# A change to a kernel

A Trainium2 kernel in raw Bass. Each change is traced through the code before it is run; then its result is given, and at the end why.

## The inputs

From the reference program:

~~~python
D_MODEL = 1024
BATCH = 1
SEQ = 256
DEPTH = 1
D_MIX = D_MODEL
HEAD_DIM = 64
MLSTM_HEADS = (D_MIX // 2) // HEAD_DIM
MOBA_HEADS = (D_MIX // 2) // HEAD_DIM
MLSTM_WIDTH = MLSTM_HEADS * HEAD_DIM
MOBA_WIDTH = MOBA_HEADS * HEAD_DIM
MLSTM_CHUNK = 128
CONV_WIDTH = 4
MOBA_BLOCK = 256
MOBA_TOPK = 3
MOBA_Q_CHUNK = 64
N_EXPERTS = 32
TOP_K = 4
D_FF = D_MODEL
SWIGLU_LIMIT = 7.0
SWIGLU_ALPHA = 1.702
PLE_DIM = 256
RMS_EPS = 1e-6
PROJ_COLS = 4 * MLSTM_WIDTH + 2 * MLSTM_HEADS + 3 * MOBA_WIDTH
kernel_name = "hymba_mlstm_moba_moe_block"
_drawn_inputs = setup_inputs
def setup_inputs(seed: int = 0) -> dict:
    key = jax.random.key(seed)
    ks = jax.random.split(key, 24)
    L = DEPTH
    def nrm(k, shape, scale):
        return jax.random.normal(k, shape, jnp.float32) * scale
    return {
        "x": nrm(ks[0], (BATCH, SEQ, D_MODEL), 1.0),
        "p": nrm(ks[1], (DEPTH, BATCH, SEQ, PLE_DIM), 1.0),
        "mix_norm_g": 1.0 + nrm(ks[2], (L, D_MODEL), 0.02),
        "w_in": nrm(ks[3], (L, D_MODEL, PROJ_COLS), D_MODEL ** -0.5),
        "conv_w": nrm(ks[4], (L, CONV_WIDTH, 2 * MLSTM_WIDTH), CONV_WIDTH ** -0.5),
        "conv_b": nrm(ks[5], (L, 2 * MLSTM_WIDTH), 0.02),
        "igate_b": nrm(ks[6], (L, MLSTM_HEADS), 0.1),
        "fgate_b": jnp.linspace(3.0, 6.0, MLSTM_HEADS, dtype=jnp.float32) + nrm(ks[7], (L, MLSTM_HEADS), 0.1),
        "mlstm_head_g": 1.0 + nrm(ks[8], (L, MLSTM_HEADS, HEAD_DIM), 0.02),
        "q_norm_g": 1.0 + nrm(ks[9], (L, HEAD_DIM), 0.02),
        "k_norm_g": 1.0 + nrm(ks[10], (L, HEAD_DIM), 0.02),
        "w_out": nrm(ks[11], (L, D_MIX, D_MODEL), D_MIX ** -0.5),
        "ffn_norm_g": 1.0 + nrm(ks[12], (L, D_MODEL), 0.02),
        "w_router": nrm(ks[13], (L, D_MODEL, N_EXPERTS), D_MODEL ** -0.5),
        "b_router": nrm(ks[14], (L, N_EXPERTS), 0.01),
        "w_gate_up": nrm(ks[15], (L, N_EXPERTS, D_MODEL, 2 * D_FF), D_MODEL ** -0.5),
        "b_gate_up": nrm(ks[16], (L, N_EXPERTS, 2 * D_FF), 0.02),
        "w_down": nrm(ks[17], (L, N_EXPERTS, D_FF, D_MODEL), D_FF ** -0.5),
        "b_down": nrm(ks[18], (L, N_EXPERTS, D_MODEL), 0.02),
        "ple_norm_g": 1.0 + nrm(ks[19], (L, D_MODEL), 0.02),
        "w_ple_gate": nrm(ks[20], (L, D_MODEL, D_MODEL), D_MODEL ** -0.5),
        "w_ple_proj": nrm(ks[21], (L, PLE_DIM, D_MODEL), PLE_DIM ** -0.5),
    }
def setup_inputs(seed=0):
    import zlib
    import numpy as np
    out = dict(_drawn_inputs(seed))
    spreads = {}
    factors = {'igate_b': 64.0,
     'q_norm_g': 4.822,
     'b_gate_up': 5.928,
     'b_down': 6.833,
     'ple_norm_g': 46.166}
    for name, (base, spread) in spreads.items():
        noise = np.random.default_rng([zlib.crc32(name.encode()), seed]).standard_normal(out[name].shape)
        drawn = base * np.exp(spread * noise) if base else spread * noise
        out[name] = __import__('jax').numpy.asarray(drawn.astype(out[name].dtype))
    for name, factor in factors.items():
        out[name] = (out[name] * factor).astype(out[name].dtype)
    return out
~~~

## The kernel

This version passes the check below. Parts that the changes do not touch are left out, as marked.

~~~python
from contextlib import ExitStack
import concourse.bass as bass
from concourse import mybir
F32 = mybir.dt.float32
I32 = mybir.dt.int32
U32 = mybir.dt.uint32
ALU = mybir.AluOpType
ACT = mybir.ActivationFunctionType
AX = mybir.AxisListType
P = 128
EPS = 1e-6
LIMIT = 7.0
ALPHA = 1.702
TOP_K = 4
MASKED = -1.0e30
RING = 10
SLOTS = 64
def hybrid_layer(nc, x, p, mix_norm_g, w_in, conv_w, conv_b, igate_b, fgate_b, mlstm_head_g, q_norm_g,
                 k_norm_g, w_out, ffn_norm_g, w_router, b_router, w_gate_up, b_gate_up, w_down, b_down,
                 ple_norm_g, w_ple_gate, w_ple_proj, out):
    S, D = x.shape[1:]
    H, DH = mlstm_head_g.shape[1:]
    E = w_router.shape[2]
    PLE = p.shape[3]
    K = D // P
# ... lines 26 to 28 left out
    PAIRS = E // 2
    NB = 512
    HALVES = D // NB
# ... lines 32 to 38 left out
    MOE0 = 9
    PRE_SLOT = [0, 1, 2, 3, 4, 5, 0, 1, 2]
    MOE_SLOT = [3, 4, 5, 6, 0, 1, 7, 2, 8, 9]
    LATE = 16 * 7
    GATE_STEPS = 10
    POST = 7
    CONSTS = 15
# ... lines 46 to 51 stand in the diff
    TRI = P + S
    ROWS = 10
    QUADS = TT * HALVES
    ROUNDS = PAIRS + 1
    assert S == 2 * P and D == 2 * NB and W == NB and 2 * DH == P and PLE == 2 * P and E == 32
    assert RING == len(MOE_SLOT)
    UP0, UP1, DOWN0, DOWN1 = [(0, 0, c) for c in range(4)], [(0, 1, c) for c in range(4)], [(1, 0, 0), (1, 0, 1)], [(1, 1, 0), (1, 1, 1)]
    STREAM = UP0 + UP1[0:1] + DOWN0 + UP1[1:4] + DOWN1
    LAST_STREAM = UP0 + UP1 + DOWN0 + DOWN1
    CHUNKS = [(pair,) + part for pair in range(PAIRS) for part in (LAST_STREAM if pair == PAIRS - 1 else STREAM)]
    assert len(CHUNKS) == PER_PASS
    AT = CHUNKS[:PLE_AT] + [None] + CHUNKS[PLE_AT:]
    HALVED = [RING, POSITIONS - 1]
    SLOT_OF = []
    for n in range(POSITIONS + FINALS):
# ... lines 67 to 74 left out
    with ctx:
        def sb(name, shape, dt=F32):
            return ctx.enter_context(nc.sbuf_tensor(name, shape, dt))
        def sem(name):
            return ctx.enter_context(nc.semaphore(name))
        hu = ctx.enter_context(nc.psum_tensor("hu", [P, 4, NB], F32))
        po = ctx.enter_context(nc.psum_tensor("po", [P, 2, NB], F32))
        aux = ctx.enter_context(nc.psum_tensor("aux", [P, 2, NB], F32))
        ring = sb("ring", [P, RING, 4096])
        ident = sb("ident", [P, P])
        iota_e = sb("iota_e", [P, E])
        iota_s = sb("iota_s", [P, SLOTS])
# ... lines 87 to 98 left out
        early = sb("early", [P, 3 * 2 * TRI + 5 * S])
# ... lines 100 to 109 left out
        gates = sb("gates", [P, TT, E])
        posm = sb("posm", [P, TT, E + 2])
# ... lines 112 to 122 left out
        tri, before, ones, dist, small = (const(n) for n in (P, P, P, TRI, 256))
        VX = TT * H * (DH + 1)
# ... lines 125 to 141 left out
        normed = ring[:, 8, 0:K * S].rearrange("p (i n) -> p i n", n=NB)
# ... lines 143 to 145 left out
        expo, dmat, smat = (early[:, i * 2 * TRI:(i + 1) * 2 * TRI].rearrange("p (a b) -> p a b", a=2) for i in range(3))
        decays = early[:, 0:2 * 2 * TRI].rearrange("p (a b) -> p a b", a=4)
        arow, mrow, negm, negmt, zrow = (early[0:H, 6 * TRI + i * S:6 * TRI + (i + 1) * S] for i in range(5))
        xg = num_xg[:, VX:VX + K * P].rearrange("p (k s) -> p k s", k=K)
        onehot = early[:, 0:S].rearrange("p (t e s) -> p t e s", t=TT, e=2)
        ghot = early[:, S:3 * S].rearrange("p (t e r s) -> p t e r s", t=TT, e=2, r=2)
        ghotT = early[:, 3 * S:5 * S].rearrange("p (e t) -> p e t", e=2)
        gatesT = early[64:64 + E, 5 * S:6 * S]
        junk = early[:, 1536:1536 + NB]
# ... lines 155 to 162 stand in the diff
        lin2 = ring[:, X3_SLOT, 0:TT * D].rearrange("p (t d) -> p t d", t=TT)
        y_junk = early[:, 2560:2560 + NB]
        x3T = ring[:, X3_SLOT, TT * D:TT * D + K * S].rearrange("p (k s) -> p k s", k=K)
        const_ready = sem("const_ready")
        zero_ready = sem("zero_ready")
        x_loaded = [sem(f"x_loaded{t}") for t in range(TT)]
        wr_loaded = sem("wr_loaded")
# ... lines 170 to 173 left out
        ring_full = [sem(f"ring_full{i}") for i in range(RING)]
        chunk_done = sem("chunk_done")
# ... lines 176 to 238 left out
        pn_ready = sem("pn_ready")
        pnT_ps = sem("pnT_ps")
        pnT_ready = sem("pnT_ready")
        bo_ps = sem("bo_ps")
        bo_ready = sem("bo_ready")
        pT_ps = sem("pT_ps")
        pT_ready = sem("pT_ready")
# ... lines 246 to 251 stand in the diff
        posm_step = sem("posm_step")
        y_done = sem("y_done")
        gatesT_ps = sem("gatesT_ps")
        gatesT_ready = sem("gatesT_ready")
        bdn_cleared = sem("bdn_cleared")
        onehot_ready = sem("onehot_ready")
        ghot_ready = sem("ghot_ready")
        ghotT_ps = sem("ghotT_ps")
        ghotT_ready = sem("ghotT_ready")
        xg_ps = sem("xg_ps")
        xg_ready = sem("xg_ready")
        glu_ready = sem("glu_ready")
        lin_ready = sem("lin_ready")
        sig_ready = sem("sig_ready")
        gated_ready = sem("gated_ready")
# ... lines 267 to 286 left out
        def wait_chunk(eng, n):
            eng.wait_ge(ring_full[PRE_SLOT[n]], 16 * PRE_SLOT[:n + 1].count(PRE_SLOT[n]))
        def wait_position(eng, ps, m):
# ... lines 290 to 292 left out
            eng.wait_ge(ring_full[slot_m], ps * (16 * in_pass) + 16 * loads)
# ... lines 294 to 297 left out
        def wait_part(eng, ps, pair, kind, e, part):
            eng.wait_ge(chunk_done, ps * PER_PASS + (MOE0 + CHUNKS.index((pair, kind, e, part)) + 1))
        def wait_released(eng, ps, m):
            if AT[m] is None:
                eng.wait_ge(ple_ready, ps * QUADS + QUADS)
            else:
                eng.wait_ge(chunk_done, ps * PER_PASS + (MOE0 + CHUNKS.index(AT[m]) + 1))
        def occupant(m):
            return max(i for i in range(min(m, POSITIONS)) if SLOT_OF[i] == SLOT_OF[m])
        def wait_final_chunk(eng, npass, c):
            slot_c = SLOT_OF[POSITIONS + c]
            in_pass = SLOT_OF[:POSITIONS].count(slot_c)
            eng.wait_ge(ring_full[slot_c], npass * (16 * in_pass) + 16 * (PRE_SLOT.count(slot_c) + 1))
        def final_slot(c, width, parts):
            return ring[:, SLOT_OF[POSITIONS + c], 0:parts * width].rearrange("p (k n) -> p k n", n=width)
        def last_of_chunk(j):
            return j + 1 == JOBS or JOB_CHUNK[j + 1] != JOB_CHUNK[j]
        def done_job(j, ins):
            ins.then_inc(chunk_done if last_of_chunk(j) else job_ps, 1)
        def wait_job(eng, j):
            if last_of_chunk(j):
# ... lines 319 to 324 stand in the diff
        def quad(buf, q):
            return buf[:, q // HALVES, (q % HALVES) * NB:(q % HALVES + 1) * NB]
        negm_d = nc.dram_tensor("negm_scratch", (H, S), F32).ap()
        block = ctx.enter_context(nc.Block())
        @block.sync
        def _(sp):
            for tt in range(TT):
                sp.dma_start(xt[:, tt, :], x_src[:, tt, :]).then_inc(x_loaded[tt], 16)
            def load(n, dst, src):
                if n >= 6:
                    sp.wait_ge(chunk_done, n - 6 + 1)
                sp.dma_start(dst, src).then_inc(ring_full[PRE_SLOT[n]], 16)
            load(0, slot(0, NB, K), w_in_k[:, :, SECTIONS[0]:SECTIONS[0] + NB])
            sp.wait_ge(zero_ready, 2)
            sp.dma_start(w_if[:, :, 0:2 * H], w_in_k[:, :, IG:IG + 2 * H]).then_inc(small_loaded, 16)
            for n in range(1, len(SECTIONS)):
                load(n, slot(n, NB, K), w_in_k[:, :, SECTIONS[n]:SECTIONS[n] + NB])
                if n == 5:
                    sp.dma_start(pt_in[:], p_src).then_inc(late_loaded, 16)
                    sp.dma_start(g_head[:], mlstm_head_g[0].rearrange("h d -> (h d)")
                                 .rearrange("(o n) -> o n", o=1).to_broadcast([P, W])).then_inc(late_loaded, 16)
                    sp.dma_start(g_perm[:], ffn_norm_g[0].rearrange("(q k) -> q k", k=K)).then_inc(late_loaded, 16)
                    sp.dma_start(brb[:], b_router.to_broadcast([P, E])).then_inc(late_loaded, 16)
            load(CHUNK_WO_B, slot(CHUNK_WO_B, D, 4), w_out_k[:, 4:8, :])
            sp.dma_start(w_r[:], w_router[0].rearrange("(k p) e -> p k e", p=P)).then_inc(wr_loaded, 16)
            for j in range(2):
                sp.dma_start(bias[32 * j:32 * j + E, :], b_gate_up[0][:, j * D:(j + 1) * D]).then_inc(late_loaded, 16)
            sp.dma_start(bias[64:64 + E, :], b_down[0]).then_inc(late_loaded, 16)
            sp.wait_ge(negm_stored, 16)
            sp.dma_start(negbc.rearrange("p h s -> p (h s)"), negm_d.rearrange("h s -> (h s)").rearrange("(o n) -> o n", o=1)
                         .to_broadcast([P, H * S])).then_inc(negbc_loaded, 16)
            load(CHUNK_WO_A, slot(CHUNK_WO_A, D, 4), w_out_k[:, 0:4, :])
            def load_position(m):
                dst = ring[:, SLOT_OF[m], :]
                full = ring_full[SLOT_OF[m]]
                if AT[m] is None:
                    sp.dma_start(w_pp, w_pp_k).then_inc(full, 16)
                    return
                pair, kind, e, part = AT[m]
                expert = 2 * pair + e
                src = dn_src[expert, part, :, :] if kind else gu_src[expert, part, :, :]
                if m in HALVED:
                    sp.dma_start(dst[:, 0:2 * D], src[:, 0:2 * D]).then_inc(half_loaded, 16)
                else:
                    sp.dma_start(dst, src).then_inc(full, 16)
            def load_second_half(m):
# ... lines 371 to 377 stand in the diff
                else:
                    wait_released(sp, ps, occupant(m))
                load_position(m)
                if m == RING:
                    wait_released(sp, ps, occupant(m))
                if m in HALVED:
                    load_second_half(m)
            FREED = [4, 5, 6, 7, 7, 8, 0, 9]
            for m in range(RING):
                if m == 6:
                    sp.wait_ge(hm_ready, 2)
                elif m == 8:
                    sp.wait_ge(lpart_ps, TT)
                elif m == 9:
                    sp.wait_ge(pos_ps, TT)
                else:
                    sp.wait_ge(chunk_done, FREED[m])
# ... lines 395 to 397 left out
            sp.wait_ge(npass_ready, 1)
            npass = sp.value_load(npass_i[0:1, 0:1], min_val=1, max_val=S // SLOTS)
            with sp.If(npass > 1):
                with sp.Fori(1, npass) as ps:
                    for m in range(RING):
                        wait_released(sp, ps - 1, max(i for i in range(POSITIONS) if SLOT_OF[i] == SLOT_OF[m]))
# ... lines 404 to 406 left out
            for c in range(2):
                wait_released(sp, npass - 1, occupant(POSITIONS + c))
                sp.dma_start(final_slot(c, D, 4), w_pg_k[:, 4 * c:4 * c + 4, :]).then_inc(ring_full[SLOT_OF[POSITIONS + c]], 16)
            for q in range(QUADS):
                sp.wait_ge(fin_step, 2 * q + 2)
                sp.dma_start(quad(out_dst, q), quad(xs, q)).then_inc(stored, 16)
            sp.wait_ge(stored, 16 * TT * HALVES)
        @block.gpsimd
        def _(pool):
# ... lines 416 to 425 left out
            for j in range(4):
                d = sel_part[32 * j:32 * j + 32, :]
                g.affine_select(out=d, in_=d, compare_op=ALU.not_equal, fill=1.0, base=0,
                                pattern=[[-1, E]], channel_multiplier=1).then_inc(const_ready, 1)
# ... lines 430 to 452 left out
            def mask_decay(h):
                pool.wait_ge(dmat_ready, h + 1)
                d = decays[:, h % 4, :].rearrange("p (b s) -> p b s", b=3)[:, 0:3:2, :]
                g.tensor_tensor(d, d, tri[:].rearrange("p (o s) -> p o s", o=1).to_broadcast([P, 2, P]),
                                ALU.mult).then_inc(dmask_ready, 1)
# ... lines 458 to 462 left out
            def output_gain(tt):
                pool.wait_ge(og_ready, tt + 1)
                g.tensor_tensor(og[:, tt, :], og[:, tt, :], g_head[:], ALU.mult).then_inc(ogg_ready, 1)
# ... lines 466 to 476 left out
            g.tensor_tensor(w_r[:], w_r[:], cols[:, :, 9:10].to_broadcast([P, K, E]), ALU.mult).then_inc(wr_ready, 1)
        @block.tensor
        def _(pe):
            mm = nc.tensor.matmul
# ... lines 481 to 492 left out
            def job(j):
                n = JOB_CHUNK[j]
                bank = hu[:, j % 2, :]
# ... lines 496 to 592 left out
            def moba_values(i):
# ... lines 594 to 598 left out
                bank = aux[:, 1, :] if i % 2 else hu[:, 3, :]
# ... lines 600 to 627 left out
            def mlstm_num(h):
# ... lines 629 to 636 left out
                bank = aux[:, h % 2, :]
                mm(bank[:, 0:n], s[:, 0:P], vx[:, 0, h, :], start=True, stop=True)
                mm(bank[:, n:2 * n], s[:, P:S], vx[:, 0, h, :], start=True, stop=False)
                mm(bank[:, n:2 * n], s[:, S:TRI], vx[:, 1, h, :], start=False, stop=True).then_inc(num_ps, 1)
# ... lines 641 to 671 left out
            w_out_part(3, range(4, 8)).then_inc(chunk_done, 1)
# ... lines 673 to 697 left out
            def logits(tt):
                pe.wait_ge(lpart_ready, tt + 1)
                mm(aux[:, tt, P:P + E], lpart[:, tt * P:(tt + 1) * P], sel_part[:], start=True, stop=True).then_inc(logit_ps, 1)
# ... lines 701 to 706 left out
            def counts(tt):
                pe.wait_ge(mask_ready, tt + 1)
                if tt == 0:
                    pe.wait_ge(hmT_ready, 2)
                    mm(po[:, 0, 0:E], before[:], mask[:, 0, :], start=True, stop=True).then_inc(pos_ps, 1)
# ... lines 712 to 718 left out
            pe.wait_ge(y_done, 1)
            quad_transposes(0, hu[:, 0, :])
            w_out_part(2, range(2, 3))
            pe.wait_ge(y_done, 2)
# ... lines 723 to 729 left out
            pe.wait_ge(y_done, 3)
            quad_transposes(2, hu[:, 2, :])
            w_out_part(3, range(2, 4)).then_inc(chunk_done, 1)
            counts(0)
            pe.wait_ge(y_done, 4)
# ... lines 735 to 738 left out
            pe.wait_ge(onehot_ready, 1)
# ... lines 740 to 743 left out
            pe.wait_ge(onehot_ready, 2)
            pe.wait_ge(xs_ready, 2 * TT)
            for c in range(2):
                gather_part(1, c, False).then_inc(xg_ps, 1)
            def gather_half(c, bank):
                for k in range(4 * c, 4 * c + 4):
                    for tt in range(TT):
                        last = mm(bank[:, (k % 4) * P:(k % 4 + 1) * P], h2[:, tt, k * P:(k + 1) * P],
                                  onehot[:, tt, :, :].rearrange("p e s -> p (e s)"), start=(tt == 0), stop=(tt == TT - 1))
                last.then_inc(xg_ps, 1)
# ... lines 754 to 757 left out
            def scatter(tt):
                for e in range(2):
                    for n in range(HALVES):
                        last = scatter_expert(HALVES * tt + n, e, aux[:, n, :])
                last.then_inc(scatter_ps, 1)
            def ple(q):
                tt, n = divmod(q, HALVES)
                for k in range(PLE // P):
                    last = mm(aux[:, n, :], pT[:, k, tt * P:(tt + 1) * P], w_pp[:, k, n * NB:(n + 1) * NB],
                              start=(k == 0), stop=(k == PLE // P - 1))
                last.then_inc(ple_ps, 1)
            def expert_rows(part, expert):
                return sel_part[32 * part:32 * part + E, expert:expert + 1].to_broadcast([E, SLOTS])
            def up_bias(e, expert):
                for b in range(2):
# ... lines 773 to 783 stand in the diff
                for f in range(4):
                    last = tr(po[:, 1, f * P:(f + 1) * P], glu[:, f:NB:4], ident[:])
                last.then_inc(actT_ps, 1)
            def gate_rows():
                for tt in range(TT):
                    last = mm(aux[64:64 + E, 0, tt * P:(tt + 1) * P], gates[:, tt, :], ident[:], start=True, stop=True)
                last.then_inc(gatesT_ps, 1)
            def bias_y(tt):
                for n in range(HALVES):
                    last = mm(aux[:, n, :], gatesT[:, tt * P:(tt + 1) * P], bias[64:64 + E, n * NB:(n + 1) * NB],
                              start=True, stop=True)
                last.then_inc(scatter_ps, 1)
            def down_rows(h, w, bank, fs):
                for f in fs:
                    for n in range(HALVES):
                        o = f * D + n * NB
                        last = mm(bank[n * SLOTS:(n + 1) * SLOTS, :], actT[:, f, h * SLOTS:(h + 1) * SLOTS], w[:, o:o + NB],
                                  start=(h == 0 and f == 0), stop=(h == 1 and f == 3), skip_group_check=True)
                return last
            pe.wait_ge(npass_ready, 1)
            npass = pe.value_load(npass_i[0:1, 0:1], min_val=1, max_val=S // SLOTS)
            with pe.Fori(0, npass) as ps:
                for pair in range(PAIRS):
                    pairs = ps * PAIRS
                    experts = ps * (2 * PAIRS)
                    def up_chunk(e, c):
                        m = position(pair, 0, e, c)
                        if m in HALVED:
# ... lines 812 to 821 stand in the diff
                        m = position(pair, 1, e, h)
                        w = ring[:, SLOT_OF[m], :]
# ... lines 824 to 831 stand in the diff
                        last.then_inc(chunk_done, 1)
                    def ple_quad(q):
# ... lines 834 to 844 stand in the diff
                        scatter(0)
                    up_chunk(0, 1)
                    if pair:
                        pe.wait_ge(y_done, ps * (QUADS * ROUNDS) + (pair * QUADS + QUADS + 2))
                        scatter(1)
                    up_chunk(0, 2)
                    pe.wait_ge(ghot_ready, pairs + (pair + 1))
                    for e in range(2):
                        for tt in range(TT):
                            last = tr(po[:, 1, e * S + tt * P:e * S + (tt + 1) * P],
                                      ghot[:, tt, e, :, :].rearrange("p r s -> p (r s)"), ident[:])
# ... lines 856 to 858 left out
                    pe.wait_ge(ghotT_ready, pairs + (pair + 1))
# ... lines 860 to 864 left out
                    if pair < PAIRS - 1:
                        if pair == PLE_PAIR:
                            wait_position(pe, ps, PLE_AT)
                            pe.wait_ge(y_done, ps * (QUADS * ROUNDS) + (pair * QUADS + 2 * QUADS))
                            ple_quad(0)
                        pe.wait_ge(actT_ready, experts + (2 * pair + 1))
                        down_chunk(0, 0, po[:, 0, :])
# ... lines 872 to 877 stand in the diff
                            bias_y(0)
                        elif pair == PLE_PAIR:
                            ple_quad(2)
                        up_chunk(1, 2)
                        if pair == 0:
                            pe.wait_ge(y_done, ps * (QUADS * ROUNDS) + (pair * QUADS + QUADS + 2))
                            bias_y(1)
# ... lines 885 to 893 stand in the diff
                        pe.wait_ge(act_ready, experts + (2 * pair + 2))
                        act_transposes()
                        pe.wait_ge(out_s_ready, experts + (2 * pair + 1))
                        pe.wait_ge(actT_ready, experts + (2 * pair + 2))
                        for h in range(2):
                            down_chunk(1, h, po[:, 0, :])
                    else:
                        for c in range(1, 4):
# ... lines 902 to 913 stand in the diff
                        pe.wait_ge(y_done, ps * (QUADS * ROUNDS) + (pair * QUADS + 2 * QUADS))
                        for q in range(QUADS):
                            scatter_expert(q, 0, LAST_BANKS[q])
                        down_chunk(1, 1, hu[:, 0, :])
                pe.wait_ge(out_s_ready, experts + 2 * PAIRS)
                for tt in range(TT):
# ... lines 920 to 926 stand in the diff
            for q in range(QUADS):
                tt, n = divmod(q, HALVES)
                for k in range(K):
                    if q == 0 and k % 4 == 0:
                        wait_final_chunk(pe, npass, k // 4)
                    if n == 0 and k == 0:
# ... lines 933 to 935 left out
                    last = mm(LAST_BANKS[q], x3T[:, k, tt * P:(tt + 1) * P],
                              final_slot(k // 4, D, 4)[:, k % 4, n * NB:(n + 1) * NB],
# ... lines 938 to 940 left out
        def _(dve):
# ... lines 942 to 947 left out
            for tt in range(TT):
                r = rstd(tt)
                v.tensor_scalar(xs[:, tt, :], xt[:, tt, :], r, None, ALU.mult).then_inc(xs_ready, 1)
                if tt == 0:
                    dve.wait_ge(cols_ps, 1)
                    v.tensor_copy(cols[:].rearrange("p k r -> p (k r)"), aux[:, 0, 0:K * ROWS]).then_inc(cols_ready, 1)
            dve.wait_ge(cols_ready, 1)
            for tt in range(TT):
                dve.wait_ge(xT_ps, 2 * tt + 2)
                v.tensor_tensor(hT[:, 4:K, tt * P:(tt + 1) * P], QUAD_BANKS[2 * tt + 1].rearrange("p (k t) -> p k t", k=4),
                                cols[:, 4:K, 0:1].to_broadcast([P, 4, P]), ALU.mult).then_inc(hT_dve, 1)
            dve.wait_ge(gpart_ps, 1)
            v.tensor_copy(gpart, aux[:, 1, 0:S]).then_inc(gpart_ready, 1)
            def normed_half(i):
# ... lines 962 to 969 left out
                v.tensor_tensor(normed[:, i % 2, :].rearrange("p (h d) -> p h d", h=H),
                                hu[:, i % 2, :].rearrange("p (h d) -> p h d", h=H),
                                small[:, 3 * H:4 * H].rearrange("p (h o) -> p h o", o=1).to_broadcast([P, H, DH]),
                                ALU.mult).then_inc(normed_ready, 1)
            def normed_transposed(i):
                dve.wait_ge(normT_ps, i + 1)
                j, tt = 4 * (i // 2), i % 2
                v.tensor_scalar(bqT[:, j:j + 4, tt * P:(tt + 1) * P],
                                aux[:, i % 2, :].rearrange("p (j t) -> p j t", j=4),
                                cols[:, 0, 7 + i // 2:8 + i // 2], DH ** -0.5 if i < 2 else 1.0,
                                ALU.mult, ALU.mult).then_inc(bqT_ready, 1)
# ... lines 981 to 1009 left out
            def moba_max(h):
# ... lines 1011 to 1013 left out
                v.scalar_tensor_tensor(out=b, in0=dist[:], scalar=slope, in1=po[:, h % 2, 0:TRI],
                                       op0=ALU.mult, op1=ALU.add).then_inc(bias_ready, 1)
# ... lines 1016 to 1019 left out
            def normalised(h):
# ... lines 1021 to 1024 left out
                for tt, (lo, hi) in enumerate(((0, P), (P, TRI))):
                    v.tensor_scalar(smat[:, h % 2, lo:hi], smat[:, h % 2, lo:hi], inv[:, tt:tt + 1], None,
                                    ALU.mult).then_inc(pn_ready, 1)
            def convolved(h):
                wait_job(dve, J_QK + h)
                src = hu[:, h % 2, 0:S]
                v.tensor_scalar(qkT[:, h, :], src, cols[:, h, 5:6], cols[:, h, 6:7], ALU.mult, ALU.add)\
                 .then_inc(conv_step, 1)
                for back in range(1, CONV):
                    dve.wait_ge(conv_step, CONV * h + back)
                    v.scalar_tensor_tensor(out=qkT[:, h, back:S], in0=src[:, 0:S - back],
                                           scalar=cols[:, h, 5 - back:6 - back], in1=qkT[:, h, back:S],
                                           op0=ALU.mult, op1=ALU.add).then_inc(conv_step, 1)
# ... lines 1038 to 1047 left out
            def residual(q):
                if q < QUADS - 1:
                    dve.wait_ge(wo_ps, q + 1)
                else:
                    dve.wait_ge(chunk_done, CHUNK_WO_A + 1)
                v.tensor_tensor(quad(xt, q), quad(xt, q), hu[:, q, :], ALU.add).then_inc(y_done, 1)
# ... lines 1054 to 1058 left out
            def mlstm_output(grp):
# ... lines 1060 to 1081 left out
                v.tensor_tensor(h3, h3, g3, ALU.mult).then_inc(hm_ready, 1)
# ... lines 1083 to 1093 left out
            def route_tile(tt):
# ... lines 1095 to 1106 left out
                v.tensor_scalar(stat[:, 32 + tt:33 + tt], top[:, tt, 0:1], -1.0, None, ALU.mult).then_inc(negtop_ready, 1)
            def positions(tt):
# ... lines 1109 to 1112 left out
                v.tensor_tensor(onehot[:, tt, :, :], iota_s[:].rearrange("p (b s) -> p b s", b=1).to_broadcast([P, 2, SLOTS]),
                                posm[:, tt, 0:2].rearrange("p (e o) -> p e o", o=1).to_broadcast([P, 2, SLOTS]),
                                ALU.is_equal).then_inc(onehot_ready, 1)
# ... lines 1116 to 1124 left out
            def weighted_scores(h):
# ... lines 1126 to 1129 left out
                v.scalar_tensor_tensor(out=smat[:, h % 2, :], in0=po[:, h % 2, 0:TRI], scalar=DH ** -0.5,
                                       in1=decays[:, h % 4, :], op0=ALU.mult, op1=ALU.mult).then_inc(smat_ready, 1)
# ... lines 1132 to 1154 left out
            def one_hot(first):
                v.tensor_tensor(onehot, iota_s[:].rearrange("p (a b s) -> p a b s", a=1, b=1).to_broadcast([P, TT, 2, SLOTS]),
                                posm[:, :, first].rearrange("p t (e o) -> p t e o", o=1).to_broadcast([P, TT, 2, SLOTS]),
                                ALU.is_equal).then_inc(onehot_ready, 1)
            routed(v.tensor_scalar(posm[:, :, E:E + 2], posm[:, :, 0:2], -float(SLOTS), None, ALU.add), False)
            routed(v.tensor_reduce(cnt[:, 0:1], po[:, 1, E:2 * E], AX.X, ALU.max), False)
            dve.wait_ge(route, steps[0])
            for j in range(1, S // SLOTS):
# ... lines 1163 to 1175 stand in the diff
            routed(v.reciprocal(stat[:, 36:38], stat[:, 34:36]))
            for tt in range(TT):
                v.tensor_scalar(gates[:, tt, :], gates[:, tt, :], stat[:, 36 + tt:37 + tt], None, ALU.mult)\
                 .then_inc(gates_ready, 1)
            dve.wait_ge(gates_ready, TT)
            def add_y(tt, banks):
                for n in range(HALVES):
                    q = tt * HALVES + n
                    v.tensor_tensor(quad(xt, q), quad(xt, q), banks[q], ALU.add).then_inc(y_done, 1)
            dve.wait_ge(npass_ready, 1)
            npass = dve.value_load(npass_i[0:1, 0:1], min_val=1, max_val=S // SLOTS)
            with dve.Fori(0, npass) as ps:
                for pair in range(PAIRS):
                    pairs = ps * PAIRS
                    experts = ps * (2 * PAIRS)
                    def activation(e):
                        n = 2 * pair + e
                        wait_part(dve, ps, pair, 0, e, 3)
# ... lines 1194 to 1202 stand in the diff
                                               op0=ALU.add, op1=ALU.mult).then_inc(act_ready, 1)
                    if pair:
# ... lines 1205 to 1220 stand in the diff
                        dve.wait_ge(scatter_ps, ps * (TT * ROUNDS) + (pair * TT + tt + 1))
                        add_y(tt, [aux[:, 0, :], aux[:, 1, :]] * TT)
                    dve.wait_ge(y_done, ps * (QUADS * ROUNDS) + (pair * QUADS + 2 * QUADS))
                    if pair == 0:
                        v.memset(bias[64:64 + E, :], 0.0).then_inc(bdn_cleared, 1)
# ... lines 1226 to 1233 stand in the diff
                for tt in range(TT):
                    dve.wait_ge(scatter_ps, ps * (TT * ROUNDS) + (PAIRS * TT + tt + 1))
                    add_y(tt, LAST_BANKS)
                dve.wait_ge(y_done, ps * (QUADS * ROUNDS) + (QUADS * ROUNDS + QUADS))
            def quad_columns(q):
                dve.wait_ge(xq_ps, QUADS + q + 1)
                for j in range(4):
                    k = 4 * (q % HALVES) + j
                    v.tensor_scalar(x3T[:, k, q // HALVES * P:(q // HALVES + 1) * P], X3_BANKS[q][:, j * P:(j + 1) * P],
                                    cols[:, k, 1:2], None, ALU.mult).then_inc(hT_dve, 1)
# ... lines 1244 to 1250 left out
            for q in range(QUADS):
                dve.wait_ge(fin_sig, q + 1)
                if q == 0:
                    dve.wait_ge(ple_ready, npass * QUADS)
                v.tensor_tensor(quad(xs, q), quad(lin2, q), quad(ple_s, q), ALU.mult).then_inc(fin_step, 1)
# ... lines 1256 to 1258 left out
        def _(act):
            a = nc.scalar
            def root(i, src, wait):
                if wait:
                    act.wait_ge(sum_ready, i - 1)
                a.activation(stat[:, 8 + i:9 + i], src, ACT.Sqrt, scale=1.0 / D, bias=eps_t[:]).then_inc(root_ready, 1)
# ... lines 1265 to 1283 left out
            for tt in range(TT):
                act.wait_ge(xT_ps, 2 * tt + 1)
                for k in range(4):
                    a.activation(hT[:, k, tt * P:(tt + 1) * P], QUAD_BANKS[2 * tt][:, k * P:(k + 1) * P], ACT.Copy,
                                 scale=cols[:, k, 0:1]).then_inc(hT_act, 1)
            act.wait_ge(root_warm, 1)
            for i in range(4):
# ... lines 1291 to 1295 left out
                a.activation(small[:, 2 * H:3 * H], small[:, 0:H], ACT.Sqrt, scale=1.0 / DH, bias=eps_t[:]).then_inc(nroot, 1)
# ... lines 1297 to 1314 left out
            def moba_pair(i):
                act.wait_ge(bo_ps, i + 1)
                a.copy(mixT[:, 4 + i, :], (aux[:, 1, :] if i % 2 else hu[:, 3, :])[:, 0:S]).then_inc(bo_ready, 1)
            def probabilities_transposed(h):
# ... lines 1319 to 1321 left out
                a.copy(dmat[:, h % 2, :], (aux[:, 0, :] if h % 2 else hu[:, 2, :])[:, 0:TRI]).then_inc(pnT_ready, 1)
# ... lines 1323 to 1341 left out
            def numerator(h):
                act.wait_ge(num_ps, h + 1)
                a.copy(num[:, :, h, :], aux[:, h % 2, 0:2 * (DH + 1)].rearrange("p (t d) -> p t d", t=TT)).then_inc(num_ready, 1)
            def output_gate(tt):
                wait_job(act, J_O + tt)
                a.activation(og[:, tt, :], hu[:, tt, :], ACT.Sigmoid).then_inc(og_ready, 1)
            def head_roots(grp):
                act.wait_ge(post_step, POST * grp + 5)
                a.activation(small[:, 88:96], small[:, 80:88], ACT.Sqrt, scale=1.0 / DH, bias=eps_t[:]).then_inc(post_act, 1)
            def output_tile(grp, bank):
                act.wait_ge(hmT_ps, grp + 1)
                a.copy(mixT[:, 2 * grp:2 * grp + 2, :].rearrange("p k s -> p (k s)"), bank).then_inc(hmT_ready, 1)
# ... lines 1354 to 1377 left out
            a.copy(pT.rearrange("p k s -> p (k s)"), aux[:, 1, :]).then_inc(pT_ready, 1)
# ... lines 1379 to 1386 left out
            def logit_rows(tt):
                act.wait_ge(lpart_ps, tt + 1)
                a.copy(lpart[:, tt * P:(tt + 1) * P], aux[:, tt, 0:P]).then_inc(lpart_ready, 1)
            def tile_h2(tt):
                act.wait_ge(rstd_ready, TT + tt + 1)
                a.activation(h2[:, tt, :].rearrange("p (k q) -> p k q", k=K), xt[:, tt, :].rearrange("p (q k) -> p k q", k=K),
                             ACT.Copy, scale=stat[:, 16 + TT + tt:17 + TT + tt]).then_inc(xs_ready, 1)
            def x2_squares(q):
                act.wait_ge(y_done, q + 1)
# ... lines 1396 to 1410 left out
            for tt in range(TT):
                act.wait_ge(negtop_ready, tt + 1)
                a.activation(gates[:, tt, :], lg[:, tt, :], ACT.Exp, bias=stat[:, 32 + tt:33 + tt]).then_inc(route_exp, 1)
            act.wait_ge(npass_ready, 1)
            npass = act.value_load(npass_i[0:1, 0:1], min_val=1, max_val=S // SLOTS)
            with act.Fori(0, npass) as ps:
                for pair in range(PAIRS):
                    pairs = ps * PAIRS
# ... lines 1419 to 1425 stand in the diff
                    def expert_out(e, bank):
                        wait_part(act, ps, pair, 1, e, 1)
                        a.copy(out_s[:, e, :], bank).then_inc(out_s_ready, 1)
                    def ple_quad(q):
                        act.wait_ge(ple_ps, ps * QUADS + (q + 1))
                        a.copy(quad(ple_s, q), aux[:, q % HALVES, :]).then_inc(ple_ready, 1)
                    act.wait_ge(ghotT_ps, pairs + (pair + 1))
                    a.copy(ghotT.rearrange("p e t -> p (e t)"), po[:, 1, :]).then_inc(ghotT_ready, 1)
                    sigmoid(0)
                    transposed_act(0)
                    if pair == 0:
                        act.wait_ge(gatesT_ps, ps + 1)
                        a.copy(gatesT, aux[64:64 + E, 0, 0:S]).then_inc(gatesT_ready, 1)
                    if pair < PAIRS - 1:
# ... lines 1440 to 1454 left out
            def quad_columns_x3(tt):
                q = 2 * tt
                act.wait_ge(xq_ps, QUADS + q + 1)
                for j in range(4):
                    a.activation(x3T[:, j, tt * P:(tt + 1) * P], X3_BANKS[q][:, j * P:(j + 1) * P], ACT.Copy,
                                 scale=cols[:, j, 1:2]).then_inc(hT_act, 1)
            def x3_squares(q):
                act.wait_ge(y_done, npass * (ROUNDS * QUADS) + (q + 1))
# ... lines 1463 to 1471 left out
            for q in range(QUADS):
# ... lines 1473 to 1475 left out
                a.activation(quad(lin2, q), LAST_BANKS[q], ACT.Sigmoid,
                             scale=stat[:, 16 + 2 * TT + tt:17 + 2 * TT + tt]).then_inc(fin_sig, 1)
# ... lines 1478 to 1494 left out
~~~

## The check

Each version is built for the chip and then run in the instruction-level simulator with its race detector on. The run must end, and the outputs must be finite and agree with the reference within bounds. A version can fail by a data race, a semaphore race, a deadlock, NaN or inf, wrong values, a read of memory that it has not written, or a refusal by the build. The simulator fills memory that was never written with NaN and refuses most reads of bytes that still belong to an earlier tile. The race detector takes semaphore waits and drains, with what follows from them, as order. Queue order serves between TensorE's matmuls and transposes, except in the row-tile case below; on another engine it does not order a compute instruction's write after an earlier compute instruction's read, whatever the distance. It also counts as data races, when nothing orders them, two engines on one PSUM bank and 32-partition quadrant, reads included; two matmuls from different row tiles of one tiling mode into one bank and quadrant; and two Pool instructions in which different Q7 cores both read or both write the same 16 partitions, the cores being counted from each operand's start partition. A wait on an engine's compute instruction covers its earlier compute instructions. Most reads of SBUF or PSUM bytes last written under another tensor's name are refused, padding included.

## Change 1, to the kernel above

~~~diff
--- before.py
+++ after.py
@@ -46,6 +46,7 @@
     PER_PAIR = 12
     PER_PASS = PER_PAIR * PAIRS
     PLE_PAIR = 12
+    NEXT_PAIR = 13
     PLE_AT = PER_PAIR * PLE_PAIR + 5
     POSITIONS = PER_PASS + 1
     FINALS = 2
@@ -155,8 +156,7 @@
         lpart = early[:, 2048:2048 + S]
         eq = early[:, 2304:2304 + S].rearrange("p (t e k) -> p t e k", t=TT, e=E)
         glu = early[:, 1536:1536 + NB]
-        lin = early[:, 2048:2048 + NB]
-        sig = early[:, 2560:2560 + NB]
+        xg0 = early[:, 2048:2048 + K * P].rearrange("p (k s) -> p k s", k=K)
         actT = early[:, 3072:3072 + NB].rearrange("p (f s) -> p f s", s=P)
         out_s = num_xg[:, 0:2 * NB].rearrange("p (e n) -> p e n", e=2)
         pT = pt_in[:].rearrange("p t n -> p (t n)").rearrange("p (k s) -> p k s", s=S)
@@ -246,6 +246,7 @@
         ple_ps = sem("ple_ps")
         ple_ready = sem("ple_ready")
         half_loaded = sem("half_loaded")
+        quarter_loaded = sem("quarter_loaded")
         half_done = sem("half_done")
         route_exp = sem("route_exp")
         npass_ready = sem("npass_ready")
@@ -319,6 +320,10 @@
                 eng.wait_ge(chunk_done, JOB_CHUNK[j] + 1)
             else:
                 eng.wait_ge(job_ps, sum(not last_of_chunk(i) for i in range(j + 1)))
+        def selections(pair):
+            return pair + 1 + (pair >= NEXT_PAIR)
+        def gathers(pair):
+            return 2 + 2 * selections(pair - 1) if pair else 2
         QUAD_BANKS = [hu[:, 2, :], hu[:, 3, :], po[:, 0, :], po[:, 1, :]]
         X3_BANKS = [po[:, 1, :], hu[:, 0, :], hu[:, 2, :], hu[:, 3, :]]
         LAST_BANKS = [aux[:, 0, :], aux[:, 1, :], hu[:, 1, :], po[:, 0, :]]
@@ -371,7 +376,11 @@
                 _, kind, e, part = AT[m]
                 expert = 2 * AT[m][0] + e
                 src = dn_src[expert, part, :, :] if kind else gu_src[expert, part, :, :]
-                sp.dma_start(ring[:, SLOT_OF[m], 2 * D:4 * D], src[:, 2 * D:4 * D]).then_inc(ring_full[SLOT_OF[m]], 16)
+                rest = 2 * D
+                if m == POSITIONS - 1:
+                    rest = 3 * D
+                    sp.dma_start(ring[:, SLOT_OF[m], 2 * D:rest], src[:, 2 * D:rest]).then_inc(quarter_loaded, 16)
+                sp.dma_start(ring[:, SLOT_OF[m], rest:4 * D], src[:, rest:4 * D]).then_inc(ring_full[SLOT_OF[m]], 16)
             def refill(ps, m):
                 if m == RING:
                     sp.wait_ge(half_done, ps + 1)
@@ -773,11 +782,11 @@
                     for n in range(HALVES):
                         mm(hu[n * SLOTS:(n + 1) * SLOTS, 2 * e + b, :], expert_rows(b, expert),
                            bias[32 * b:32 * b + E, n * NB:(n + 1) * NB], start=False, stop=False, skip_group_check=True)
-            def up_block(e, w, k):
+            def up_block(e, rows_of, w, k):
                 for b in range(2):
                     for n in range(HALVES):
                         o = k % 2 * 2 * D + b * D + n * NB
-                        last = mm(hu[n * SLOTS:(n + 1) * SLOTS, 2 * e + b, :], xg[:, k, e * SLOTS:(e + 1) * SLOTS],
+                        last = mm(hu[n * SLOTS:(n + 1) * SLOTS, 2 * e + b, :], rows_of[:, k, e * SLOTS:(e + 1) * SLOTS],
                                   w[:, o:o + NB], start=(k == 0), stop=(k == K - 1), skip_group_check=True)
                 return last
             def act_transposes():
@@ -812,10 +821,11 @@
                             wait_half(pe, ps, m)
                         wait_position(pe, ps, m)
                         w = ring[:, SLOT_OF[m], :]
-                        last = up_block(e, w, 2 * c)
+                        rows_of = xg if pair else xg0
+                        last = up_block(e, rows_of, w, 2 * c)
                         if m == 0:
                             last.then_inc(half_done, 1)
-                        up_block(e, w, 2 * c + 1).then_inc(chunk_done, 1)
+                        up_block(e, rows_of, w, 2 * c + 1).then_inc(chunk_done, 1)
                         if c == 2:
                             up_bias(e, 2 * pair + e)
                     def down_chunk(e, h, bank):
@@ -824,8 +834,10 @@
                         if m in HALVED:
                             wait_half(pe, ps, m)
                             down_rows(h, w, bank, range(0, 2))
+                            pe.wait_ge(quarter_loaded, ps * 16 + 16)
+                            down_rows(h, w, bank, range(2, 3))
                             wait_position(pe, ps, m)
-                            last = down_rows(h, w, bank, range(2, 4))
+                            last = down_rows(h, w, bank, range(3, 4))
                         else:
                             wait_position(pe, ps, m)
                             last = down_rows(h, w, bank, range(4))
@@ -834,11 +846,11 @@
                         if q >= HALVES:
                             pe.wait_ge(ple_ready, ps * QUADS + (q - HALVES + 1))
                         ple(q)
-                    pe.wait_ge(xg_ready, ps * (2 * PAIRS) + (2 * pair + 1))
+                    pe.wait_ge(xg_ready, ps * (2 * PAIRS) + (gathers(pair) - 1))
                     if pair == 0:
                         pe.wait_ge(y_done, ps * (QUADS * ROUNDS) + QUADS)
                     up_chunk(0, 0)
-                    pe.wait_ge(xg_ready, ps * (2 * PAIRS) + (2 * pair + 2))
+                    pe.wait_ge(xg_ready, ps * (2 * PAIRS) + gathers(pair))
                     if pair:
                         pe.wait_ge(out_s_ready, experts + 2 * pair)
                         pe.wait_ge(ghotT_ready, pairs + pair)
@@ -872,6 +884,11 @@
                         if pair == PLE_PAIR:
                             ple_quad(1)
                         down_chunk(0, 1, po[:, 0, :])
+                        if pair == NEXT_PAIR:
+                            pe.wait_ge(onehot_ready, pairs + (selections(pair) + 1))
+                            pe.wait_ge(y_done, ps * (QUADS * ROUNDS) + (pair * QUADS + 2 * QUADS))
+                            for c in range(2):
+                                gather_half(c, aux[:, c, :])
                         up_chunk(1, 1)
                         if pair == 0:
                             pe.wait_ge(gatesT_ready, ps + 1)
@@ -885,9 +902,11 @@
                         elif pair == PLE_PAIR:
                             ple_quad(3)
                         up_chunk(1, 3)
-                        pe.wait_ge(onehot_ready, pairs + (pair + 3))
+                        pe.wait_ge(onehot_ready, pairs + (selections(pair) + 2))
                         if pair == PLE_PAIR:
                             pe.wait_ge(ple_ready, ps * QUADS + QUADS)
+                        elif pair == NEXT_PAIR:
+                            pe.wait_ge(xg_ready, ps * (2 * PAIRS) + (gathers(pair) + 2))
                         pe.wait_ge(y_done, ps * (QUADS * ROUNDS) + (pair * QUADS + 2 * QUADS))
                         for c in range(2):
                             gather_half(c, aux[:, c, :])
@@ -902,12 +921,9 @@
                             up_chunk(1, c)
                         pe.wait_ge(actT_ready, experts + (2 * pair + 1))
                         down_chunk(0, 0, po[:, 0, :])
+                        down_chunk(0, 1, po[:, 0, :])
                         pe.wait_ge(act_ready, experts + (2 * pair + 2))
-                        pe.wait_ge(onehot_ready, pairs + (pair + 3))
-                        gather_half(0, hu[:, 2, :])
-                        down_chunk(0, 1, po[:, 0, :])
                         act_transposes()
-                        gather_half(1, hu[:, 3, :])
                         pe.wait_ge(actT_ready, experts + (2 * pair + 2))
                         down_chunk(1, 0, hu[:, 0, :])
                         pe.wait_ge(out_s_ready, experts + (2 * pair + 1))
@@ -920,7 +936,6 @@
                     for n in range(HALVES):
                         last = scatter_expert(HALVES * tt + n, 1, LAST_BANKS[HALVES * tt + n])
                     last.then_inc(scatter_ps, 1)
-                pe.wait_ge(xg_ready, ps * (2 * PAIRS) + (2 * PAIRS + 2))
             for q in range(QUADS):
                 pe.wait_ge(y_done, npass * (ROUNDS * QUADS) + (q + 1))
                 quad_transposes(q, X3_BANKS[q])
@@ -1163,13 +1178,13 @@
                 routed(v.tensor_scalar(cnt[:, j:j + 1], cnt[:, 0:1], float(j * SLOTS), None, ALU.is_gt), j == 3)
             routed(v.tensor_reduce(cnt[:, 4:5], cnt[:, 1:4], AX.X, ALU.add))
             v.tensor_scalar(npass_i[:], cnt[0:1, 4:5], 1.0, None, ALU.add).then_inc(npass_ready, 1)
-            def gathered(count, banks):
+            def gathered(count, banks, rows_of):
                 for c in range(2):
                     dve.wait_ge(xg_ps, count + (c + 1))
-                    v.tensor_tensor(xg[:, 4 * c:4 * c + 4, :], banks[:, c, :].rearrange("p (k s) -> p k s", k=4),
+                    v.tensor_tensor(rows_of[:, 4 * c:4 * c + 4, :], banks[:, c, :].rearrange("p (k s) -> p k s", k=4),
                                     g_perm[:, 4 * c:4 * c + 4].rearrange("p (k o) -> p k o", o=1).to_broadcast([P, 4, P]),
                                     ALU.mult).then_inc(xg_ready, 1)
-            gathered(0, hu[:, 2:4, :])
+            gathered(0, hu[:, 2:4, :], xg0)
             dve.wait_ge(route_exp, TT)
             routed(v.tensor_tensor(gates[:], gates[:], mask[:], ALU.mult))
             routed(v.tensor_reduce(stat[:, 34:36], gates[:], AX.X, ALU.add))
@@ -1194,9 +1209,10 @@
                         if e:
                             dve.wait_ge(actT_ps, experts + n)
                         v.tensor_scalar(glu, hu[:, 2 * e, :], LIMIT, None, ALU.min).then_inc(glu_ready, 1)
-                        v.tensor_scalar(lin, hu[:, 2 * e + 1, :], LIMIT, -LIMIT, ALU.min, ALU.max).then_inc(lin_ready, 1)
+                        lin = hu[:, 2 * e + 1, :]
+                        v.tensor_scalar(lin, lin, LIMIT, -LIMIT, ALU.min, ALU.max).then_inc(lin_ready, 1)
                         dve.wait_ge(sig_ready, experts + (n + 1))
-                        v.tensor_tensor(glu, glu, sig, ALU.mult).then_inc(gated_ready, 1)
+                        v.tensor_tensor(glu, glu, hu[:, 2 * e, :], ALU.mult).then_inc(gated_ready, 1)
                         dve.wait_ge(lin_ready, experts + (n + 1))
                         dve.wait_ge(gated_ready, experts + (n + 1))
                         v.scalar_tensor_tensor(out=glu, in0=lin, scalar=1.0, in1=glu,
@@ -1205,16 +1221,17 @@
                         wait_part(dve, ps, pair - 1, 1, 1, 1)
                     else:
                         dve.wait_ge(chunk_done, ps * PER_PASS + MOE0)
-                    dve.wait_ge(onehot_ready, pairs + (pair + 2))
                     for tt in range(TT):
-                        last = v.tensor_tensor(ghot[:, tt, :, :, :],
-                                               onehot[:, tt, :, :].rearrange("p e (r s) -> p e r s", r=1).to_broadcast([P, 2, 2, SLOTS]),
-                                               gates[:, tt, 2 * pair:2 * pair + 2].rearrange("p (e r s) -> p e r s", r=1, s=1)
-                                               .to_broadcast([P, 2, 2, SLOTS]), ALU.mult)
+                        for e in range(2):
+                            n = 2 * pair + e
+                            last = v.tensor_scalar(ghot[:, tt, e, :, :],
+                                                   iota_s[:].rearrange("p (r s) -> p r s", r=1).to_broadcast([P, 2, SLOTS]),
+                                                   posm[:, tt, n:n + 1], gates[:, tt, n:n + 1], ALU.is_equal, ALU.mult)
                     last.then_inc(ghot_ready, 1)
-                    dve.wait_ge(ghot_ready, pairs + (pair + 1))
-                    dve.wait_ge(xg_ps, ps * (2 * PAIRS) + (2 * pair + 2))
-                    one_hot(slice(2 * pair + 2, 2 * pair + 4))
+                    if pair < PAIRS - 1:
+                        dve.wait_ge(xg_ps, ps * (2 * PAIRS) + gathers(pair))
+                        first = E if pair == NEXT_PAIR else 2 * pair + 2
+                        one_hot(slice(first, first + 2))
                     if pair == 0:
                         activation(0)
                     for tt in range(TT):
@@ -1226,8 +1243,13 @@
                         dve.wait_ge(bdn_cleared, ps + 1)
                     else:
                         activation(0)
+                    if pair == NEXT_PAIR:
+                        gathered(ps * (2 * PAIRS) + gathers(pair), aux, xg0)
+                        one_hot(slice(2 * pair + 2, 2 * pair + 4))
                     activation(1)
-                    gathered(ps * (2 * PAIRS) + (2 * pair + 2), hu[:, 2:4, :] if pair == PAIRS - 1 else aux)
+                    if pair < PAIRS - 1:
+                        gathered(ps * (2 * PAIRS) + (gathers(pair + 1) - 2), aux, xg)
+                dve.wait_ge(ghot_ready, pairs + PAIRS)
                 dve.wait_ge(onehot_ready, pairs + (PAIRS + 2))
                 v.tensor_scalar(posm[:], posm[:], -float(SLOTS), None, ALU.add).then_inc(posm_step, 1)
                 dve.wait_ge(posm_step, ps + 1)
@@ -1419,7 +1441,7 @@
                     experts = ps * (2 * PAIRS)
                     def sigmoid(e):
                         act.wait_ge(glu_ready, experts + (2 * pair + e + 1))
-                        a.activation(sig, glu, ACT.Sigmoid, scale=ALPHA).then_inc(sig_ready, 1)
+                        a.activation(hu[:, 2 * e, :], glu, ACT.Sigmoid, scale=ALPHA).then_inc(sig_ready, 1)
                     def transposed_act(e):
                         act.wait_ge(actT_ps, experts + (2 * pair + e + 1))
                         a.copy(actT.rearrange("p f s -> p (f s)"), po[:, 1, :]).then_inc(actT_ready, 1)
~~~

### Trace

**Step 1. Hunks in order.**
- `NEXT_PAIR = 13` is new.
- `lin` (early 2048:2560) and `sig` (2560:3072) go. `xg0` takes early 2048:3072.
- Semaphore `quarter_loaded` is new.
- `selections` and `gathers` are counting helpers.
- `load_second_half`: at `m == POSITIONS - 1` the rest is split in two, and the third quarter raises `quarter_loaded`.
- `up_block` takes `rows_of`; `up_chunk` reads `xg0` for pair 0.
- `down_chunk`: in the `m in HALVED` branch a wait on `quarter_loaded` and a split of rows 2 and 3.
- PE waits on `xg_ready` and `onehot_ready` are recounted; there is an extra gather into aux at pair 13; the last pair's gathers into hu 2 and 3 and the end wait go.
- DVE: `gathered` takes `rows_of`; `lin` is clamped in place in hu bank 2e+1; the sigmoid is read from hu bank 2e; `ghot` is built from `iota_s`, `posm` and `gates`; `one_hot` is conditional; a `ghot_ready` wait is added before the `posm` update.
- ACT: the sigmoid writes hu bank 2e.

**Step 2. Space and aliases of `xg0`.** `early` has 3·2·384 + 5·256 = 3584 columns. K·P = 1024, so `xg0` ends at 3072, where `actT` starts. It covers `lpart`, `eq` and `y_junk`. `lpart` is read by `logits` on the PE before the gathers whose `xg_ps` the DVE awaits. The readers of `eq` are left out. `y_junk` users are also left out. ACT's `tile_h2` feeds `xs_ready`, which the PE awaits ahead of the first `xg_ps`, so ACT work issued before it is covered.

**Step 3. Gather counts.** Does each pass still give 32? Pairs 0 to 14 give 2 each (30) and pair 13 gives 2 more, so 32 = 2·PAIRS, on top of the initial 2. `gathers(0)` = 2, `gathers(1)` = 4, `gathers(13)` = 28, `gathers(14)` = 32, `gathers(15)` = 34. At pair 13 the DVE calls `gathered(28, aux, xg0)`, waiting for 29 and 30, then `gathered(30, aux, xg)`, waiting for 31 and 32. Pass 1 starts by waiting for 33 and 34, and 34 have come. These counts agree.

**Step 4. One-hot counts.** Initial 2, plus 15 + 1 per pass = PAIRS. Pair 0 ends with a PE wait for 1 + 2 = 3. Pair 13 waits for 15 + 1 = 16 (2 + 13 + 1), then 17. Pair 14 waits for 18, as does the DVE at the end of the pass. Columns E:E+2 of `posm` hold the first two experts' positions minus 64, which is what the next pass needs.

**Step 5. Order inside pair 13.** Could the extra gather close a cycle? The DVE does ghot, one_hot(E), add_y, activation(0), gathered(28), one_hot(28:30), activation(1). The PE's extra gather needs onehot 16 and y_done, and both come before the DVE waits for `xg_ps` 29. The later gather into aux waits for `xg_ready` 30, so the DVE has finished reading the banks. No cycle lies here.

**Step 6. Sigmoid and clamp in PSUM.** ACT writes hu bank 2e after `glu_ready`, while the DVE clamps in bank 2e+1: these are different banks. The DVE then reads bank 2e after `sig_ready`. `v.tensor_tensor(glu, glu, hu[:, 2 * e, :], ...)` and the `scalar_tensor_tensor` each have one PSUM tensor input, within the limit the Trainium skill gives under PSUM, and the writes are fp32. Reuse by the PE follows `act_ready`, printed for e = 1; the e = 0 wait stands in left-out lines 856 to 864.

**Step 7. `ghot`.** The output [P, 2, 64] matches the broadcast `iota_s`; `posm[:, tt, n:n+1]` and `gates[:, tt, n:n+1]` are fp32 pointer scalars. The removed `onehot_ready` wait guarded a read that no longer exists. The removed `ghot_ready` wait guarded `onehot` against being overwritten while that read ran. The `posm` update now follows `dve.wait_ge(ghot_ready, pairs + PAIRS)`.

**Step 8. Which chunks are in `HALVED`?** `HALVED = [RING, POSITIONS - 1]` = [10, 192]. Only 192 raises `quarter_loaded`. Is position 10 an up chunk, which `down_chunk` would never see? `STREAM` is UP0 (positions 0 to 3), UP1[0] (4), DOWN0 (5, 6), UP1[1:4] (7 to 9), DOWN1 (10, 11). `PLE_AT` = 12·12 + 5 = 149, so nothing is inserted before 10. `AT[10]` = (0, 1, 1, 0): pair 0, down, expert 1, half 0. It is a down chunk, and `down_chunk(1, 0, po[:, 0, :])` of pair 0 takes the `m in HALVED` branch.

**Step 9. Run pass 0, pair 0 by hand.** The body of `position` is left out; its arguments and the `AT` table make it the index of the chunk. For m = 10 the PE does `wait_half`, then `down_rows(h, w, bank, range(0, 2))`, then `pe.wait_ge(quarter_loaded, ps * 16 + 16)`, which is 16. On SP, `load_second_half(10)` has `rest = 2 * D`, skips the `if m == POSITIONS - 1` body, and raises only `ring_full`. `quarter_loaded` is therefore 0.

**Step 10. Can SP reach position 192 while the PE stands there?** The increment comes in `load_second_half(192)`, behind `wait_released(sp, ps, occupant(m))`. The occupant of 192's slot is a ring neighbour late in the pass. Its release is `chunk_done` at least MOE0 + its index + 1, far above the 9 + 10 = 19 increments made before chunk 10 finishes. Even the next load into position 10's own slot needs `chunk_done` 20. The PE raises `chunk_done` for chunk 10 only by `last.then_inc(chunk_done, 1)` after the quarter wait. So SP waits for the PE's `chunk_done`, and the PE waits for SP's `quarter_loaded`. No other printed line increments `quarter_loaded`.

**Step 11. Remaining places.** The last pair loses its gathers into hu 2 and 3, and the PE's end wait on `xg_ready` goes with them. Those banks' last DVE reader is activation(1), covered by the `act_ready` wait. `down_chunk(0, 1)` before `act_transposes` keeps `actT` intact until `actT_ps`. The row splits keep `start` at f == 0 and `stop` at f == 3.

**Step 12. Weighing.** The counts, the PSUM reuse and the new `ghot` hold on the printed lines. The quarter wait is placed on both halved positions while the load is split for one only. It blocks in the first pair of the first pass on every schedule, before pair 13 or the last pair is reached. The forecast is a deadlock between the PE and SP at position 10.

Verdict before the run: it deadlocks (chance of passing: 3 in 100).

### Result

The version deadlocked.

~~~text
DeadlockException: Deadlock detected!
simulate(): machine quiescent with 46 timeline(s) still parked — deadlock:
  core 0 I-121: parked on SemWait { wait: SyncWait { sync_type: semaphore, id: 119, ant_name: Some("chunk_done"), wait_mode: sem_ge_imm, wait_value: Some(20), wait_reg: None }, receive_overhead_ns: 0 }
  core 0 I-2095: parked on SemWait { wait: SyncWait { sync_type: semaphore, id: 193, ant_name: Some("quarter_loaded"), wait_mode: sem_ge_reg, wait_value: None, wait_reg: Some("PE_tmp_2092") }, receive_overhead_ns: 29 }
  core 0 I-5444: parked on SemWait { wait: SyncWait { sync_type: semaphore, id: 119, ant_name: Some("chunk_done"), wait_mode: sem_ge_reg, wait_value: None, wait_reg: Some("DVE_tmp_5441") }, receive_overhead_ns: 7 }
[cut]
~~~

## Trying a fix

Steps 9 and 10 found this fault. The PE parks at I-2095 on `quarter_loaded`, while I-121 waits for `chunk_done` 20 = 9 + 10 + 1, which only chunk 10 supplies. The wait must stand for the position whose load is split.

~~~diff
--- before.py
+++ after.py
@@ -835,8 +835,11 @@
                             wait_half(pe, ps, m)
                             down_rows(h, w, bank, range(0, 2))
-                            pe.wait_ge(quarter_loaded, ps * 16 + 16)
-                            down_rows(h, w, bank, range(2, 3))
+                            rest = 2
+                            if m == POSITIONS - 1:
+                                pe.wait_ge(quarter_loaded, ps * 16 + 16)
+                                down_rows(h, w, bank, range(2, 3))
+                                rest = 3
                             wait_position(pe, ps, m)
-                            last = down_rows(h, w, bank, range(3, 4))
+                            last = down_rows(h, w, bank, range(rest, 4))
                         else:
                             wait_position(pe, ps, m)
~~~

Position 10 again waits for its whole slot before rows 2 and 3, and needs no quarter. Position 192 raises `quarter_loaded` by 16 once per pass, which matches `ps * 16 + 16`. Each position still multiplies all four rows once. The remaining risk is a second fault behind the deadlock, in the clamp within PSUM, the reuse of `early` by `xg0` or the gather at pair 13. Their printed counts agree, so a pass is likely. Chance of passing: 86 in 100.

The patched version passed the check.

The pass confirms that the wait at position 10 was the fault and that no second one shows in the simulator; the patched version was not run on a chip. The patch cures it: position 192 keeps its split load and its quarter wait, and no order is added. Nothing of the change is given up. The other place to mend was `load_second_half`, by splitting position 10's load as well, with both waits recounted: `quarter_loaded` would then rise by 32 a pass, and `ps * 16 + 16` would no longer stand for position 192. No hunk was tested alone.

## Why change 1 failed

On every path that reaches a wait, the increments that it counts must be able to occur without anything that comes after the wait. The rule comes from the code. Before the change the halved branch waited only by `wait_half` and `wait_position`, and SP raises `half_loaded` and `ring_full` for both members of `HALVED`. The Trainium skill's page on debugging hangs names unsatisfiable semaphore waits as a cause of kernel hangs, so a chip would hang as well.

The trace in hindsight. The forecast of a deadlock was right, and by the real cause. Steps 8 to 10 decided it, and they hold. Recounted, `gathers(13)` = 28, `gathers(14)` = 32 and `gathers(15)` = 34, and the one-hot counts 16, 17 and 18 hold too.

Steps 2 and 6 rested partly on left-out lines (readers of `eq`, users of `y_junk`, the PE's wait for expert 0), and step 9 inferred what `position` returns. Step 12 therefore said too much in saying that the PSUM reuse holds on the printed lines. The message bears out step 9. The patched version keeps the `xg0` alias and the in-place PSUM clamp and passes, which settles those doubts for the simulator alone.

To carry over. When a transfer is split for one member of a list and gets its own semaphore, list every member that enters the consumer's branch and check that the producer raises the semaphore for each, without waiting for anything that the consumer does only after its wait.
